# A change to a kernel

A Trainium2 kernel in raw Bass. Each change is traced through the code before it is run; then its result is given, and at the end why.

## The inputs

From the reference program:

~~~python
D_MODEL = 1024
BATCH = 1
SEQ = 256
DEPTH = 2
DEC_BATCH = 8
DEC_SEQ = 1
PAST_LEN = 1024
PAGE_SIZE = 128
PLE_DIM = 256
SSD_EXPAND = 2
SSD_D_INNER = SSD_EXPAND * D_MODEL
SSD_HEADDIM = 64
SSD_HEADS = SSD_D_INNER // SSD_HEADDIM
SSD_GROUPS = 4
SSD_HPG = SSD_HEADS // SSD_GROUPS
SSD_STATE = 128
SSD_CONV = 4
SSD_CHUNK = 128
SSD_CONV_DIM = SSD_D_INNER + 2 * SSD_GROUPS * SSD_STATE
SSD_IN_DIM = SSD_D_INNER + SSD_CONV_DIM + SSD_HEADS
NSA_HEADS = 16
NSA_KV_HEADS = 4
NSA_REP = NSA_HEADS // NSA_KV_HEADS
NSA_HEAD_DIM = D_MODEL // NSA_HEADS
NSA_BLOCK = 64
NSA_TOP_BLOCKS = 16
NSA_WINDOW = 512
NSA_QBLK = 16
NSA_KV_SLOTS = 4
NSA_IN_DIM = NSA_HEADS * NSA_HEAD_DIM + 6 * NSA_KV_HEADS * NSA_HEAD_DIM + 3 * NSA_HEADS
N_EXPERTS = 16
N_EXPERT_GROUPS = 4
EXPERTS_PER_GROUP = N_EXPERTS // N_EXPERT_GROUPS
MOE_TOP_K = 2
D_FF_EXPERT = 512
N_SSD_LAYERS = (DEPTH + 1) // 2
N_NSA_LAYERS = DEPTH // 2
DEEPNORM_ALPHA = (2.0 * DEPTH) ** 0.25
LN_EPS = 1e-5
~~~

The reference program's inputs, by name, type and shape:

~~~text
x_prompt: float32 [1, 256, 1024]
x_sample: float32 [8, 1, 1024]
state_ssm: float32 [1, 8, 32, 64, 128]
state_conv: float32 [1, 8, 3, 3072]
cache_kv: float32 [1, 80, 128, 4, 4, 64]
cache_win: float32 [1, 8, 512, 2, 4, 64]
page_table: int32 [8, 8]
p_prompt: float32 [2, 1, 256, 256]
p_sample: float32 [2, 8, 1, 256]
ssd_w_in: float32 [1, 1024, 5152]
ssd_conv_w: float32 [1, 4, 3072]
ssd_conv_b: float32 [1, 3072]
ssd_dt_bias: float32 [1, 32]
ssd_a_log: float32 [1, 32]
ssd_d: float32 [1, 32]
ssd_norm_g: float32 [1, 2048]
ssd_w_out: float32 [1, 2048, 1024]
nsa_w_in: float32 [1, 1024, 2608]
nsa_pos_w: float32 [1, 2, 64, 4]
nsa_w_out: float32 [1, 1024, 1024]
ln1_g: float32 [2, 1024]
ln1_b: float32 [2, 1024]
ln2_g: float32 [2, 1024]
ln2_b: float32 [2, 1024]
router_w: float32 [1024, 16]
router_bias: float32 [16]
moe_w_gate: float32 [2, 16, 1024, 512]
moe_w_up: float32 [2, 16, 1024, 512]
moe_w_down: float32 [2, 16, 512, 1024]
ple_proj: float32 [2, 256, 1024]
ple_gate: float32 [2, 1024, 1024]
~~~

## The kernel

This version passes the check below. Parts that the changes do not touch are left out, as marked.

~~~python
from contextlib import ExitStack
import numpy as np
import concourse.bass as bass
from concourse import mybir
F32 = mybir.dt.float32
I32 = mybir.dt.int32
ALU = mybir.AluOpType
ACT = mybir.ActivationFunctionType
AX = mybir.AxisListType
P = 128
D = 1024
KD = D // P
SEQ = 256
DB = 8
T = SEQ + DB
# ... lines 16 to 19 left out
JC = CD // P
AH, AKV, REP, BLK, WIN, PAST, PAGE = 16, 4, 4, 64, 512, 1024, 128
NPG = PAST // PAGE
NBP = PAST // BLK
QS = 64 ** -0.5
KVT = 6 * AKV * 64 // P
NE, FF, EG = 16, 512, 4
# ... lines 27 to 30 left out
class Chain:
    def __init__(self, sem):
        self.sem, self.n = sem, 0
# ... lines 34 to 37 left out
def trunk(nc, I, O):
    root = ExitStack()
    with root:
        def sem(name):
            return root.enter_context(nc.semaphore(name))
        def keep(name, shape, dt=F32):
            return root.enter_context(nc.sbuf_tensor(name, shape, dt))
        ring = keep("expert_ring", [P, 2, 3 * CH])
        ring_b, ring_c = keep("expert_ring_b", [P, 2 * KD * T]), keep("expert_ring_c", [P, CH])
        mixed = keep("gates_and_hidden", [P, NE // 2 * T + 2 * FF])
        xT = keep("xT", [P, KD, T])
        ident = keep("ident", [P, P])
        ones = keep("ones", [P, P])
        m384 = keep("m384", [P, 3 * P])
        lnp = keep("lnp", [P, 2, 4, KD])
        rw = keep("router_w", [P, KD, NE])
        rbias = keep("router_bias", [P, NE])
        epst = keep("eps", [P, 1])
# ... lines 56 to 62 left out
        dve_step, act_step, pool_step = (Chain(sem(n)) for n in ("dve_step", "act_step", "pool_step"))
# ... lines 64 to 74 left out
        proj_done, proj_taken = sem("proj_done"), sem("proj_taken")
        x_rows = [nc.dram_tensor(f"x_rows{L}", [T, D], F32, kind="Internal").ap() for L in range(2)]
        def load_unit(sp, L, n, dst, part=slice(0, CH)):
            i, r = n // 6, n % 6
            src = I[("moe_w_gate", "moe_w_up", "moe_w_down")[r // 2]][NE * L + 2 * i + r % 2] if i < NE // 2 else I["ple_gate"][2 * L + r]
# ... lines 80 to 86 left out
        ld_cmp, c_used = [sem(f"ld_cmp{n}") for n in range(3)], sem("c_used")
# ... lines 88 to 94 left out
        def cmp_multiply(eng, b, a):
            x = cmp_buffer(b)[:, :, a, :].rearrange("p n (c l) -> p n c l", l=BLK)
            return eng.tensor_tensor(x, x, wb[:, a:a + 1, :].unsqueeze(1).to_broadcast([P, NPG, 2, BLK]), ALU.mult)
# ... lines 98 to 106 stand in the diff
        over_sems = [[sem(f"over{L}_{n}") for n in ("ld", "dve", "pe", "act")] for L in range(2)]
        win_out = sem("win_out")
        ssd_sems = []
# ... lines 110 to 112 left out
        with ExitStack() as ssd:
            def sb(name, shape, dt=F32):
                return ssd.enter_context(nc.sbuf_tensor(name, shape, dt))
# ... lines 116 to 143 left out
            early = mixed[:, 0:12 * P]
# ... lines 145 to 161 left out
            pt = [ssd.enter_context(nc.psum_tensor(f"ss{i}", [P, 512], F32)) for i in range(8)]
# ... lines 163 to 169 left out
            o_done, o_taken, d0, t0 = proj_done, proj_taken, JC + 1, 2 * JC + 1
            taken = lambda m: 2 * m + 1
# ... lines 172 to 193 left out
            with nc.Block() as block:
# ... lines 195 to 298 left out
                def _(pool):
# ... lines 300 to 325 left out
                    pool.wait_ge(s_sq, 1)
                    s = zs[:, :, SEQ:T].rearrange("p (g a) t -> p g a t", a=4)
                    pool_step(pool, G.tensor_tensor(s[:, :, 0:2], s[:, :, 0:2], s[:, :, 2:4], ALU.add))
                    G.tensor_tensor(s[:, :, 0], s[:, :, 0], s[:, :, 1], ALU.add).then_inc(s_sum, 1)
                    add_squares(2)
# ... lines 331 to 336 stand in the diff
                    def silu(m):
                        act.wait_ge(conv_done, m)
                        A(cv[:, conv_at[m - 1], :], cacc[:, m % 2, :], ACT.Silu).then_inc(silu_done, 1)
                    def take_z(j):
                        act.wait_ge(z_done, j + 1)
                        A(zs[:, j, :], z_bank[:, 0:T], ACT.Copy).then_inc(z_taken, 1)
# ... lines 343 to 430 left out
                def _(pe):
                    tr, mm = nc.tensor.transpose, nc.tensor.matmul
                    tri = m384[:, 0:P]
# ... lines 434 to 508 left out
                    def y_pair(j):
# ... lines 510 to 516 left out
                        for s in range(2):
                            h, half = 2 * j + s, 64 * s
                            mm(yb[half:half + 64, P:SEQ], xd[:, 1, h * HD:(h + 1) * HD], mm_[:, h % 4, SEQ:3 * P], start=False, stop=True,
                               skip_group_check=True).then_inc(y_done, 1)
# ... lines 521 to 618 left out
                def _(dve):
# ... lines 620 to 771 left out
                    dve_step(dve, V.reciprocal(wst[:], wst[:]))
                    V.tensor_tensor(wb[:], wb[:], wst[:].unsqueeze(2).to_broadcast([P, 4, BLK]), ALU.mult)
                    for m in range(KD):
                        dve.wait_ge(o_done, d0 + m + 1)
# ... lines 776 to 837 stand in the diff
            r_log, r_sig, r_turn, r_gate, r_rank, r_slots, r_xtr, r_xtok, r_idx, r_tok, r_rows, r_got, r_over, r_evac, r_row0, r_row1 = router_sems
            gathered, packed, gu_half, gu_done, silu_ok, hid_ok, turned, ht_ok, down_done, ys_ok, sc_done, acc_ok = moe_sems
            tile3 = [(0, P), (P, P), (SEQ, DB)]
            NF, NP2 = FF // P, NE // 2
            n1, n2, n8 = NP2 * L, 2 * NP2 * L, 8 * NP2 * L
            with ExitStack() as st:
                def sb(name, shape, dt=F32):
                    return st.enter_context(nc.sbuf_tensor(f"{name}{L}", shape, dt))
                ple = sb("ple_projected", [P, KD, T])
                acc = sb("acc", [P, KD, T])
# ... lines 848 to 850 left out
                gto = sb("gates_over", [NE, T])
# ... lines 852 to 854 left out
                xg = sb("x_packed", [P, KD, 2 * CAP])
                sg = sb("silu_gate", [P, FF])
                sel, cmp5, eq5, rank, insel, gs, best = (
                    sb("sel", [P, 3, NE]), sb("cmp", [P, 3, EG, EG, EG]), sb("eq", [P, 3, EG, EG, EG]),
                    sb("rank", [P, 3, NE]), sb("insel", [P, 3, NE]), sb("gs", [P, 3, EG]), sb("best", [P, 3, EG]))
                score, wsum, slot, gover, cmax = sb("score", [P, 3, NE]), sb("wsum", [P, 3]), sb("slot", [P, 3, NE]), sb("gover", [P, 3, NE]), sb("cmax", [1, 1])
# ... lines 861 to 867 stand in the diff
                ohid = over[:, 3 * T:(3 + NF) * T].rearrange("p (f t) -> p f t", f=NF)
                rs, sgm = sgt[:, 0:2, :], sgt[:, 2:4, :]
                gb = [st.enter_context(nc.psum_tensor(f"mg{L}{n}", [P, 512], F32)) for n in range(2)]
# ... lines 871 to 887 stand in the diff
                    n = eng.value_load(most[0:1, 0:1], min_val=0, max_val=T)
                    with eng.If(n > CAP):
                        if first is not None:
                            first()
# ... lines 892 to 895 left out
                with nc.Block() as block:
                    @block.sync
                    def _(sp):
# ... lines 899 to 916 left out
                        def over_load(e):
                            sp.wait_ge(o_dve, NDV * e + 1)
                            for w, name in enumerate(("moe_w_gate", "moe_w_up", "moe_w_down")):
                                src = I[name][bass.ds(NE * L + e, 1)].rearrange("a p n -> (a p) n")
# ... lines 921 to 925 left out
                        if L == 0:
                            load_cmp(sp, 0, page)
                            sp.wait_ge(sc_done, n8 + 8 * NP2)
# ... lines 929 to 932 left out
                        if out is not None:
                            for m in range(0, KD, 2):
                                sp.wait_ge(e_out, KD * L + m + 2)
                                store(sp, out[:, m:m + 2, :], xT[:, m:m + 2, :])
                    @block.tensor
                    def _(pe):
                        tr, mm = nc.tensor.transpose, nc.tensor.matmul
# ... lines 940 to 1006 stand in the diff
                            for q, (t0, n) in enumerate(tile3):
# ... lines 1008 to 1014 stand in the diff
                                for k in range(4):
                                    last = tr(gb[a][:, k * P:(k + 1) * P], xrow[:, i % 2, (4 * a + k) * P:(4 * a + k + 1) * P], ident[:])
                                last.then_inc(gathered, 1)
# ... lines 1018 to 1056 left out
                        def down(i):
                            pe.wait_ge(ht_ok, n1 + i + 1)
                            if i >= 1:
                                pe.wait_ge(ys_ok, n2 + 2 * i)
                            for s in range(2):
                                landed(6 * i + 4 + s)
                            for a in range(2):
                                for k in range(NF):
                                    for s in range(2):
                                        o = k * D + a * 512
                                        last = mm(ob[2 + a][s * CAP:(s + 1) * CAP, :], ht[:, k, s * CAP:(s + 1) * CAP], unit(6 * i + 4 + s)[:, o:o + 512],
                                                  start=k == 0, stop=k == NF - 1)
# ... lines 1069 to 1079 stand in the diff
                                scatter(i - 1)
                            up(i)
                            if i == 0:
# ... lines 1083 to 1086 left out
                            if i < NP2 - 2:
                                slot_token(i + 2, 1, ob[1], T)
                                slot_token(i + 2, 2, ob[1], T).then_inc(r_idx, 1)
# ... lines 1090 to 1111 left out
                        for m in range(KD):
# ... lines 1113 to 1123 left out
                            if m == 0:
                                pe.wait_ge(ln_total, L + 1)
                                mm(hb[0][:, 0:T], ones[:], rs[:, 0, :], start=True, stop=True).then_inc(s_mean, 1)
                            if m == 2:
                                pe.wait_ge(ln_squares, L + 1)
                                mm(hb[1][:, 0:T], ones[:], rs[:, 1, :], start=True, stop=True).then_inc(s_var, 1)
                    @block.scalar
                    def _(act):
                        A_ = nc.scalar.activation
# ... lines 1133 to 1160 stand in the diff
                                act.wait_ge(hid_ok, n1 + i)
                            A_(sg[:], hb[0][:], ACT.Silu).then_inc(silu_ok, 1)
                            if i == 0:
# ... lines 1164 to 1168 left out
                            A_(ht[:].rearrange("p f c -> p (f c)"), ob[0][:], ACT.Copy).then_inc(ht_ok, 1)
# ... lines 1170 to 1186 left out
                        for k in range(KD):
                            act.wait_ge(s_cent, KD * ln_b.use + k + 1)
                            A_(xT[:, k, :], acc[:, k, :], ACT.Square).then_inc(s_sq, 1)
                        act.wait_ge(s_var, ln_b.use + 1)
                        A_(rs[:, 1, :], hb[1][:, 0:T], ACT.Sqrt, scale=1.0 / D, bias=epst[:, 0:1]).then_inc(s_sqrt, 1)
                        A_(sg[0:1, FF - 1:FF], epst[0:1, 0:1], ACT.Sigmoid)
                        for m in range(KD):
                            act.wait_ge(e_evac, KD * L + m + 1)
                            if m >= 2:
                                act.wait_ge(e_out, KD * L + m - 1)
                            A_(sgm[:, m % 2, :], gate_ev[:, m % 2, 0:T], ACT.Sigmoid, bias=gate_ev[:, m % 2, T:T + 1]).then_inc(e_sig, 1)
                            act.wait_ge(s_rs, KD * ln_b.use + m + 1)
# ... lines 1199 to 1211 stand in the diff
                            a = acc[:, 0, :] if k == 1 else rs[:, 0, :]
                            if k < KD - 1:
                                pool_step(pool, G.tensor_tensor(rs[:, 0, :], a, acc[:, k, :], ALU.add))
                            else:
                                G.tensor_tensor(rs[:, 0, :], a, acc[:, k, :], ALU.add).then_inc(ln_total, 1)
                        for k in range(1, KD):
                            pool.wait_ge(s_sq, KD * ln_b.use + k + 1)
                            a = xT[:, 0, :] if k == 1 else rs[:, 1, :]
                            if k < KD - 1:
# ... lines 1221 to 1251 stand in the diff
                        dve_step(dve, V.tensor_scalar(insel[:], rank[:], 1.5, None, ALU.is_lt))
                        dve_step(dve, V.tensor_tensor(rank[:], sel[:], insel[:], ALU.mult))
                        dve_step(dve, V.tensor_reduce(gs[:].rearrange("p q g -> p (q g)"), rank[:].rearrange("p q (g j) -> p (q g) j", j=EG), AX.X, ALU.add))
# ... lines 1255 to 1263 left out
                        V.tensor_tensor(i3, i3, best[:].rearrange("p q g -> p (q g)").unsqueeze(2).to_broadcast([P, 3 * EG, EG]), ALU.mult).then_inc(r_gate, 1)
                        dve.wait_ge(r_gate, 2 * L + 1)
                        dve_step(dve, V.tensor_tensor(rank[:], insel[:], score[:], ALU.mult))
                        dve_step(dve, V.tensor_reduce(wsum[:], rank[:], AX.X, ALU.add))
# ... lines 1268 to 1274 stand in the diff
                        dve_step(dve, i1)
                        def onehot(e0, e1):
                            for q0, q1, n in ((0, 2, P), (2, 3, DB)):
                                V.tensor_tensor(sel1[0:n, q0:q1, e0 * CAP:e1 * CAP].rearrange("p q (e c) -> p q e c", c=CAP),
                                                slot[0:n, q0:q1, e0:e1].unsqueeze(3).to_broadcast([n, q1 - q0, e1 - e0, CAP]),
                                                iota64[0:n, :].unsqueeze(1).unsqueeze(1).to_broadcast([n, q1 - q0, e1 - e0, CAP]), ALU.is_equal).then_inc(r_slots, 1)
                        def slot_gates(i, n, bank, at):
                            V.tensor_copy(idxi[:, i:i + n], bank[:, at:at + 17 * n].rearrange("p (i c) -> p i c", c=17)[:, :, 0]).then_inc(r_tok, 1)
                            V.tensor_copy(idxf[:, i:i + n], bank[:, at:at + 17 * n].rearrange("p (i c) -> p i c", c=17)[:, :, 0])
                            for h in range(2):
                                r = slice(64 * h, 64 * h + 64)
                                i1 = V.tensor_copy(gcol[r, i:i + n], bank[r, at + 1 + 2 * i:at + 1 + 2 * i + 19 * n].rearrange("p (i c) -> p i c", c=19)[:, :, h])
                            dve_step(dve, i1)
                        def scatter_gates(i):
                            return V.tensor_scalar(sgt[:, i, :], iotaT[:], idxf[:, i:i + 1], gcol[:, i:i + 1], ALU.is_equal, ALU.mult)
                        onehot(0, 2)
                        onehot(2, 4)
# ... lines 1292 to 1307 stand in the diff
                                dve.wait_ge(sc_done, n8 + 8 * i + d + 1)
                                if i >= 1:
                                    dve.wait_ge(acc_ok, n8 + 8 * (i - 1) + d + 1)
                                V.tensor_tensor(acc[:, d, :], acc[:, d, :], sc_bank[d % 4][:, 0:T], ALU.add).then_inc(acc_ok, 1)
                        for i in range(NP2):
                            if i >= 1:
                                add(i - 1)
                            dve.wait_ge(silu_ok, n1 + i + 1)
                            dve.wait_ge(gu_done, n2 + 2 * i + 2)
                            if i >= 1:
# ... lines 1318 to 1324 stand in the diff
                            V.memset(gox, 0.0).then_inc(o_dve, 1)
                        def over_add(e):
                            dve.wait_ge(o_dve, NDV * e + 1)
                            V.tensor_scalar(gox, gto[:], ident[0:NE, bass.ds(e, 1)], None, ALU.mult).then_inc(o_dve, 1)
                            for f in range(NF):
                                dve.wait_ge(o_act, NF * e + f + 1)
                                V.tensor_tensor(ohu, hb[1][:, 0:T], osg, ALU.mult).then_inc(o_dve, 1)
                                dve.wait_ge(o_dve, NDV * e + 3 + 2 * f)
                                V.tensor_tensor(ohid[:, f, :], gb[0][:, 0:T], ohu, ALU.mult).then_inc(o_dve, 1)
# ... lines 1334 to 1341 left out
                        V.memset(cmax[:], 0.0).then_inc(r_over, 1)
                        add(NP2 - 1)
                        dve.wait_ge(s_mean, ln_b.use + 1)
                        dve_step(dve, V.tensor_scalar(rs[:, 0, :], hb[0][:, 0:T], 1.0 / D, None, ALU.mult))
                        for k in range(KD):
                            dve.wait_ge(s_gc, KD * ln_b.use + k + 1)
                            V.tensor_tensor(acc[:, k, :], acc[:, k, :], rs[:, 0, :], ALU.subtract).then_inc(s_cent, 1)
                        if L == 0:
                            dve.wait_ge(ld_cmp[cmp_slot(0)], 16 * NPG)
                            for a in range(4):
                                i1 = cmp_multiply(V, 0, a)
# ... lines 1353 to 1359 stand in the diff
                            dve_step(dve, V.tensor_tensor(sgm[:, m % 2, :], sgm[:, m % 2, :], ple[:, m, :], ALU.mult))
                            dve.wait_ge(s_out, KD * ln_b.use + m + 1)
                            V.tensor_tensor(xT[:, m, :], sgm[:, m % 2, :], acc[:, m, :], ALU.add).then_inc(e_out, 1)
                        for m in range(KD):
# ... lines 1364 to 1368 left out
                            V.scalar_tensor_tensor(ev[:, 0:T], rs[:, 0, :], ev[:, T + 1:T + 2], ev[:, 0:T], ALU.mult, ALU.add).then_inc(e_evac, 1)
# ... lines 1370 to 1373 left out
        with ExitStack() as nsa:
            def sb(name, shape, dt=F32):
                return nsa.enter_context(nc.sbuf_tensor(name, shape, dt))
# ... lines 1377 to 1402 left out
            sc, pcn, nb, tmp = sb("s_cmp", [P, NBP]), sb("p_cmp", [P, NBP]), sb("block_bias", [P, NBP]), sb("imp_tmp", [P, NBP])
# ... lines 1404 to 1417 left out
            tile_done, tile_taken, d0, t0 = proj_done, proj_taken, JC + 1 + KD, 2 * JC + 1 + KD
            o_done, o_taken = proj_done, proj_taken
            od0, ot0 = (n + JC + 2 * KD + KVT + 2 for n in (0, JC))
# ... lines 1421 to 1428 left out
            score_done, soft_done, ex_done, wgt_ok, scaled, tr_ok, pts_ok, pv_ok, ot_ok = (
# ... lines 1430 to 1437 left out
            def load_kv(sp, j, page):
                s = KV_SLOT[j]
                for g in range(4):
                    if j < 4:
                        b, table, first = 2 * g + j % 2, "ksel_pages", 4 * (j // 2)
# ... lines 1443 to 1448 left out
                    else:
                        b, table, first = 2 * g + (j - 6) // 3, "vsel_pages", 4 * ((j - 6) % 3)
                    for q in range(4):
                        src = I[table][bass.ds(page[b * NPG + first + q], 1)].rearrange("a p c -> (a p) c")
                        sp.dma_start(kv_buf[s][:, (4 * g + q) * 256:(4 * g + q + 1) * 256], src).then_inc(ld_kv[s], 16)
            with nc.Block() as block:
# ... lines 1455 to 1511 left out
                def _(pool):
# ... lines 1513 to 1516 left out
                            cmp_multiply(nc.gpsimd, b, a).then_inc(c_mult, 1)
                    for u in range(NU):
                        pool.wait_ge(wgt_ok, u + 1)
# ... lines 1520 to 1525 stand in the diff
                    for m in range(NT):
                        c, s = m // 4, (m // 4) % 2
                        if m % 4 == 0:
                            pe.wait_ge(ld_chunk[s], n_base[s] + 16 * (c // 2 + 1))
                        if m >= 8:
                            pe.wait_ge(tile_taken, t0 + m - 7)
# ... lines 1532 to 1536 left out
                    def score(pair):
# ... lines 1538 to 1555 left out
                    def values(pair):
                        i, v = pair // 2, pair % 2
                        ob = pt[4 + i % 2]
# ... lines 1559 to 1568 left out
                        for half in range(2):
                            vw = slice(v * 256 + (2 * (i // 4) + half) * 64, v * 256 + (2 * (i // 4) + half) * 64 + 64)
                            mm(ob[64 * half:64 * half + 64, P:SEQ], vtok[:, 1, vw], pts[:, half, SEQ:3 * P], start=False, stop=v == 1,
                               skip_group_check=True).then_inc(pv_ok, 1)
# ... lines 1573 to 1740 left out
                def _(act):
                    A_ = nc.scalar.activation
# ... lines 1743 to 2006 left out
    tri = (r[:, None] <= r[None, :]).astype(np.float32)
# ... lines 2008 to 2033 left out
def kernel(x_prompt, x_sample, state_ssm, state_conv, cache_kv, cache_win, page_table, p_prompt, p_sample,
# ... lines 2035 to 2083 left out
    I = {n: nc.dram_tensor("in_" + n, a.shape, mybir.dt.from_np(a.dtype), kind="ExternalInput").ap() for n, a in ins.items()}
# ... lines 2085 to 2098 left out
~~~

## The check

Each version is built for the chip and then run in the instruction-level simulator with its race detector on. The run must end, and the outputs must be finite and agree with the reference within bounds. A version can fail by a data race, a semaphore race, a deadlock, NaN or inf, wrong values, a read of memory that it has not written, or a refusal by the build. The simulator fills memory that was never written with NaN and refuses most reads of bytes that still belong to an earlier tile.

## Change 1, to the kernel above

~~~diff
--- before.py
+++ after.py
@@ -98,9 +98,15 @@
         def cmp_sum(eng, b, a):
             x = cmp_buffer(b)[:, :, a, :].rearrange("p n (c l) -> p n c l", l=BLK)
             return eng.tensor_reduce(kcd[:, a, b, :].rearrange("p (n c) -> p n c", c=2), x, AX.X, ALU.add)
+        tile_sum = mixed[:, T:2 * T]
+        def add_tiles(pool, taken):
+            for m in range(1, KD - 1):
+                pool.wait_ge(proj_taken, taken + m + 1)
+                pool_step(pool, nc.gpsimd.tensor_tensor(tile_sum, xT[:, 0, :] if m == 1 else tile_sum, xT[:, m, :], ALU.add))
         def unit_value(L, n):
             return 16 * (L * 8 + n // 8 + 1 + (n >= 8)) if n % 8 < 2 else 16 * (L * 6 + n // 8 + 1)
         ln_sems = [sem("ln_" + n) for n in ("mean", "cent", "sq", "var", "sqrt", "norm", "scaled", "out")]
+        a_small, a_taken = sem("a_small"), sem("a_small_taken")
         ln_total, ln_squares, ln_inv = [sem("ln_" + n) for n in ("total", "squares", "inv")]
         router_sems = [sem("r_" + n) for n in ("log", "sig", "turn", "gate", "rank", "slots", "xtr", "xtok", "idx", "tok", "rows", "got", "over", "evac", "row0", "row1")]
         moe_sems = [sem("m_" + n) for n in ("gather", "packed", "gate_half", "gate_up", "silu", "hid", "turned", "ht", "down", "ys", "scatter", "acc")]
@@ -331,6 +337,7 @@
                     to_end(3)
                     gate(3)
                     add_squares(3)
+                    add_tiles(pool, t0)
                 @block.scalar
                 def _(act):
                     A = nc.scalar.activation
@@ -776,62 +783,11 @@
                         V.scalar_tensor_tensor(xT[:, m, :], xT[:, m, :], ALPHA, o_bank[m][:, 0:T], ALU.mult, ALU.add).then_inc(o_taken, 1)
         nc.clear_and_free_semaphores(ssd_sems)
         class Norm:
-            def __init__(self, L, which, src, sq, rs, pm, pv, sc):
-                self.src, self.sq, self.rs, self.pm, self.pv, self.sc = src, sq, rs, pm, pv, sc
+            def __init__(self, L, which):
                 self.use = 2 * L + which
                 self.g, self.b = lnp[:, L, 2 * which, :], lnp[:, L, 2 * which + 1, :]
-            def pe(self, pe, ready=None, between=None):
-                s_mean, s_cent, s_sq, s_var, s_sqrt, s_rs, s_gc, s_out = ln_sems
-                for k in range(KD):
-                    if ready is not None:
-                        ready(k)
-                    last = nc.tensor.matmul(self.pm[:, 0:T], ones[:], self.src[:, k, :], start=k == 0, stop=k == KD - 1)
-                last.then_inc(s_mean, 1)
-                if between is not None:
-                    between()
-                for k in range(KD):
-                    pe.wait_ge(s_sq, KD * self.use + k + 1)
-                    last = nc.tensor.matmul(self.pv[:, 0:T], ones[:], self.sq[:, k, :], start=k == 0, stop=k == KD - 1)
-                last.then_inc(s_var, 1)
-            def act(self, act, sigmoid_table, first=None, between=None):
-                s_mean, s_cent, s_sq, s_var, s_sqrt, s_rs, s_gc, s_out = ln_sems
-                for k in range(KD):
-                    act.wait_ge(s_cent, KD * self.use + k + 1)
-                    nc.scalar.activation(self.sq[:, k, :], self.src[:, k, :], ACT.Square).then_inc(s_sq, 1)
-                act.wait_ge(s_var, self.use + 1)
-                nc.scalar.activation(self.rs[:, 1, :], self.pv[:, 0:T], ACT.Sqrt, scale=1.0 / D, bias=epst[:, 0:1]).then_inc(s_sqrt, 1)
-                nc.scalar.activation(sigmoid_table, epst[0:1, 0:1], ACT.Sigmoid)
-                if first is not None:
-                    first()
-                for k in range(KD):
-                    if k == 3 and between is not None:
-                        between()
-                    act.wait_ge(s_rs, KD * self.use + k + 1)
-                    nc.scalar.activation(self.src[:, k, :], self.src[:, k, :], ACT.Identity, scale=self.g[:, k:k + 1], bias=self.b[:, k:k + 1]).then_inc(s_out, 1)
-            def dve(self, dve, between=None):
-                s_mean, s_cent, s_sq, s_var, s_sqrt, s_rs, s_gc, s_out = ln_sems
-                V = nc.vector
-                V.tensor_copy(self.sc[:, 0:KD, T:T + 1], self.b.unsqueeze(2))
-                V.memset(self.sc[:, KD, T:T + 1], 1.0)
-                dve.wait_ge(s_mean, self.use + 1)
-                dve_step(dve, V.tensor_scalar(self.rs[:, 0, :], self.pm[:, 0:T], 1.0 / D, None, ALU.mult))
-                for k in range(KD):
-                    V.tensor_tensor(self.src[:, k, :], self.src[:, k, :], self.rs[:, 0, :], ALU.subtract).then_inc(s_cent, 1)
-                for k in range(KD):
-                    dve.wait_ge(s_cent, KD * self.use + k + 1)
-                    V.tensor_scalar(self.sc[:, k, 0:T], self.src[:, k, :], self.g[:, k:k + 1], None, ALU.mult).then_inc(s_gc, 1)
-                dve.wait_ge(s_sqrt, self.use + 1)
-                dve_step(dve, V.reciprocal(self.sc[:, KD, 0:T], self.rs[:, 1, :]))
-                dve.wait_ge(s_sq, KD * self.use + KD)
-                dve.wait_ge(s_gc, KD * self.use + KD)
-                for k in range(KD):
-                    V.tensor_tensor(self.src[:, k, :], self.src[:, k, :], self.sc[:, KD, 0:T], ALU.mult).then_inc(s_rs, 1)
-                    if k == KD // 2 - 1 and between is not None:
-                        between()
             def scaled_ready(self, eng, k):
                 eng.wait_ge(ln_sems[-2], KD * self.use + k + 1)
-            def out_ready(self, eng, k):
-                eng.wait_ge(ln_sems[-1], KD * self.use + k + 1)
         CAP = 64
         def tail(L, out=None):
             ld_p, e_done, e_sig, e_out, e_proj, e_pre, e_evac = ple_sems
@@ -861,7 +817,6 @@
                 route = sb("token_and_gates", [P, 3, 1 + NE])
                 sel1 = sb("slot_onehot", [P, 3, NE * CAP])
                 idxf, idxi, gcol = sb("slot_token", [P, NP2]), sb("slot_token_int", [P, NP2], I32), sb("slot_gate", [P, NP2])
-                scT = sg[0:NE, 0:T]
                 xtok = [xrow[:, 0, :], xrow[:, 1, :], ys[:]]
                 over = xrow[:].rearrange("p a b -> p (a b)")
                 osg, ohu, gox = over[:, 0:T], over[:, T:2 * T], over[0:NE, 2 * T:3 * T]
@@ -871,17 +826,21 @@
                 hb = [st.enter_context(nc.psum_tensor(f"mh{L}{n}", [P, 512], F32)) for n in range(2)]
                 ob = [st.enter_context(nc.psum_tensor(f"mo{L}{n}", [P, 512], F32)) for n in range(4)]
                 scaled = sel1[:].rearrange("p q s -> p (q s)")[:, 0:(KD + 1) * (T + 2)].rearrange("p (k t) -> p k t", k=KD + 1)
-                log_ev = sg[0:NE, 0:T + 1]
+                log_ev = sg[:, 0:T]
                 gate_ev = xg[:].rearrange("p k c -> p (k c)")[:, 0:2 * (T + 2)].rearrange("p (a t) -> p a t", a=2)
                 gate_bank = [ob[2], ob[3], ob[0], gb[0], ob[1], gb[1]]
                 s_mean, s_cent, s_sq, s_var, s_sqrt, s_rs, s_gc, s_out = ln_sems
-                ln_a = Norm(L, 0, xT, acc, rs, gb[0], gb[1], scaled)
-                ln_b = Norm(L, 1, acc, xT, rs, hb[0], hb[1], scaled)
+                ln_a, ln_b = Norm(L, 0), Norm(L, 1)
+                ua = ln_a.use
+                early = sel1[:].rearrange("p q s -> p (q s)")
+                rwg = early[:, 0:KD * 32].rearrange("p (k e) -> p k e", k=KD)
+                fold, bias_row, rtok = early[:, 256:256 + 32], early[:, 288:288 + NE], early[:, 320:323]
+                logit = early[:, 336:336 + 3 * NE].rearrange("p (q e) -> p q e", q=3)
                 unit = lambda n: ring[:, (n % 8) // 3, ((n % 8) % 3) * CH:((n % 8) % 3 + 1) * CH] if n % 8 < 6 else (ring_b[:, 0:CH], ring_c[:])[n % 8 - 6]
                 row = [r_row0, r_row1]
-                xtr_bank = [gb[0], gb[1], ob[0], ob[1], gb[0], gb[1]]
+                xtr_bank = [gb[0], ob[0], ob[1], gb[1], gb[0], ob[0]]
                 sc_bank = [ob[0], gb[0], ob[1], gb[1]]
-                p_bank = [ob[n] for n in (0, 1, 2, 3, 2, 3, 2, 3)]
+                p_bank = [ob[2 + n % 2] for n in range(KD)]
                 o_ld, o_dve, o_pe, o_act = over_sems[L]
                 NPE, NDV = 1 + NF + KD, 1 + 2 * NF + KD
                 def overflow(eng, body, first=None, last=None):
@@ -940,67 +899,66 @@
                         def project(m):
                             if m == 0:
                                 pe.wait_ge(ld_p, 32 * L + 32)
-                            if m >= 4:
+                                pe.wait_ge(a_taken, 2 * L + 2)
+                            if m >= 2:
                                 pe.wait_ge(e_pre, KD * L + m - 1)
                             for k in range(2):
                                 last = mm(p_bank[m][:, 0:T], wple[:, k, m * P:(m + 1) * P], pT[:, k, :], start=k == 0, stop=k == 1)
                             last.then_inc(e_proj, 1)
-                        ln_a.pe(pe, between=lambda: project(0))
+                        mm(gb[0][:, 0:T], ones[:], tile_sum, start=True, stop=False)
+                        mm(gb[0][:, 0:T], ones[:], xT[:, KD - 1, :], start=False, stop=True).then_inc(s_mean, 1)
                         for k in range(KD):
-                            ln_a.scaled_ready(pe, k)
-                            last = mm(hb[0][0:NE, 0:T + 1], rw[:, k, :], scaled[:, k, 0:T + 1], start=k == 0, stop=k == KD - 1)
+                            last = mm(ob[3][:, 0:NE], ln_a.b[:, k:k + 1].to_broadcast([P, P]), rw[:, k, :], start=k == 0, stop=k == KD - 1)
+                        last.then_inc(a_small, 1)
+                        for k in range(KD):
+                            pe.wait_ge(s_sq, KD * ua + k + 1)
+                            last = mm(gb[1][:, 0:T], ones[:], acc[:, k, :], start=k == 0, stop=k == KD - 1)
+                        last.then_inc(s_var, 1)
+                        pe.wait_ge(s_gc, KD * (ua + 1))
+                        for k in range(KD):
+                            c = slice(32 * (k % 4), 32 * (k % 4) + 32)
+                            last = mm(hb[0][c, 0:T], rwg[:, k, :], xT[:, k, :], start=k < 4, stop=k >= 4, skip_group_check=True)
                         last.then_inc(r_log, 1)
+                        pe.wait_ge(s_sqrt, ua + 1)
+                        for q, (t0, n) in enumerate(tile3):
+                            last = tr(ob[2][0:n, q:q + 1], rs[0:1, 1, t0:t0 + n], ident[0:1, 0:1])
+                        last.then_inc(a_small, 1)
+                        pe.wait_ge(r_evac, L + 1)
+                        for q, (t0, n) in enumerate(tile3):
+                            last = mm(hb[1][0:n, q * NE:(q + 1) * NE], log_ev[:, t0:t0 + n], fold[:, 0:NE], start=True, stop=True)
+                        last.then_inc(r_turn, 1)
                         def turn_x(c):
                             t0, n = tile3[c // 2]
                             if c >= 4:
                                 pe.wait_ge(r_xtok, 6 * L + c - 3)
-                            elif c >= 2:
-                                pe.wait_ge(e_pre, KD * L + c - 1)
-                            ln_a.out_ready(pe, 4 * (c % 2) + 3)
                             for a in range(4):
                                 last = tr(xtr_bank[c][0:n, a * P:(a + 1) * P], xT[:, 4 * (c % 2) + a, t0:t0 + n], ident[:])
                             last.then_inc(r_xtr, 1)
-                        project(1)
-                        pe.wait_ge(r_sig, L + 1)
-                        for q, (t0, n) in enumerate(tile3):
-                            last = tr(hb[1][0:n, q * NE:(q + 1) * NE], scT[:, t0:t0 + n], ident[0:NE, 0:NE])
-                        last.then_inc(r_turn, 1)
-                        project(2)
-                        project(3)
-                        turn_x(0)
-                        turn_x(1)
-                        for c in range(2, 6):
+                        for c in range(6):
                             turn_x(c)
-                        project(4)
                         pe.wait_ge(r_gate, 2 * L + 1)
                         tri = m384[:, 0:P]
                         for q, (t0, n) in enumerate(tile3):
                             for p in range(q):
                                 mm(hb[0][0:n, q * NE:(q + 1) * NE], ones[:, 0:n], insel[:, p, :], start=p == 0, stop=False)
-                            mm(hb[0][0:n, q * NE:(q + 1) * NE], tri[0:n, 0:n], insel[0:n, q, :], start=q == 0, stop=True)
+                            last = mm(hb[0][0:n, q * NE:(q + 1) * NE], tri[0:n, 0:n], insel[0:n, q, :], start=q == 0, stop=True)
+                        last.then_inc(r_rank, 1)
                         for q, (t0, n) in enumerate(tile3):
-                            last = mm(hb[0][:, 3 * NE:4 * NE], ones[0:n, :], insel[0:n, q, :], start=q == 0, stop=q == 2)
+                            last = mm(hb[1][:, 0:NE], ones[0:n, :], insel[0:n, q, :], start=q == 0, stop=q == 2)
                         last.then_inc(r_rank, 1)
                         def slot_token(i, q, bank, at):
                             n = tile3[q][1]
                             return mm(bank[:, at:at + 1 + NE], sel1[0:n, q, i * P:(i + 1) * P], route[0:n, q, :], start=q == 0, stop=q == 2)
-                        project(5)
-                        project(6)
-                        project(7)
-                        pe.wait_ge(r_slots, 6 * L + 2)
+                        project(0)
+                        pe.wait_ge(r_gate, 2 * L + 2)
                         pe.wait_ge(r_xtok, 6 * L + 6)
-                        for a in range(2):
-                            for k in range(4):
-                                d = 4 * a + k
-                                for q, (t0, n) in enumerate(tile3):
-                                    last = mm(gb[a][:, k * P:(k + 1) * P], xtok[q][0:n, d * P:(d + 1) * P], sel1[0:n, q, 0:P], start=q == 0, stop=q == 2)
-                            last.then_inc(gathered, 1)
-                        pe.wait_ge(r_gate, 2 * L + 2)
-                        pe.wait_ge(r_slots, 6 * L + 4)
                         for i in range(2):
+                            pe.wait_ge(r_slots, 6 * L + 2 * i + 2)
                             for q in range(3):
-                                last = slot_token(i, q, ob[0], i * (1 + NE))
-                        last.then_inc(r_idx, 1)
+                                last = slot_token(i, q, ob[i], 0)
+                            last.then_inc(r_idx, 1)
+                        for m in range(1, KD):
+                            project(m)
                         def gates_over():
                             pe.wait_ge(e_pre, KD * (L + 1))
                             pe.wait_ge(r_over, 2 * L + 1)
@@ -1008,7 +966,7 @@
                                 last = tr(ob[2][0:NE, t0:t0 + n], gover[0:n, q, :], ident[0:n, 0:n])
                             last.then_inc(r_got, 1)
                         def turn_rows(i):
-                            pe.wait_ge(row[i % 2], 16 * (4 * L + i // 2 + 1 if i % 2 else 3 * L + i // 2))
+                            pe.wait_ge(row[i % 2], 16 * (4 * L + i // 2 + 1))
                             for a in range(2):
                                 if i >= 2:
                                     pe.wait_ge(acc_ok, n8 + 8 * (i - 2) + 6 + 2 * a)
@@ -1069,11 +1027,12 @@
                             last.then_inc(down_done, 1)
                         def scatter(i):
                             pe.wait_ge(ys_ok, n2 + 2 * i + 2)
-                            pe.wait_ge(r_tok, 14 * L + min(2 * i + 4, 14))
+                            pe.wait_ge(r_tok, 15 * L + min(2 * i + 5, 15))
                             for d in range(KD):
                                 if 8 * i + d >= 4:
                                     pe.wait_ge(acc_ok, n8 + 8 * i + d - 3)
                                 mm(sc_bank[d % 4][:, 0:T], ys[:, d * P:(d + 1) * P], sgt[:, i, :], start=True, stop=True).then_inc(sc_done, 1)
+                        turn_rows(0)
                         for i in range(NP2):
                             gate(i)
                             if i >= 1:
@@ -1133,28 +1092,35 @@
                         def take_projected(m):
                             act.wait_ge(e_proj, KD * L + m + 1)
                             A_(ple[:, m, :], p_bank[m][:, 0:T], ACT.Copy).then_inc(e_pre, 1)
-                        def score_sigmoid():
-                            act.wait_ge(r_evac, L + 1)
-                            A_(scT, log_ev[:, 0:T], ACT.Sigmoid, bias=log_ev[:, T:T + 1]).then_inc(r_sig, 1)
-                        ln_a.act(act, sg[0:1, FF - 1:FF], lambda: take_projected(0), score_sigmoid)
-                        for m in range(1, 4):
-                            take_projected(m)
+                        for k in range(KD):
+                            act.wait_ge(s_cent, KD * ua + k + 1)
+                            A_(acc[:, k, :], xT[:, k, :], ACT.Square, scale=1.0 / 32).then_inc(s_sq, 1)
+                        act.wait_ge(s_var, ua + 1)
+                        A_(rs[:, 1, :], gb[1][:, 0:T], ACT.Sqrt, bias=epst[:, 0:1]).then_inc(s_sqrt, 1)
+                        A_(gto[0:1, 0:1], epst[0:1, 0:1], ACT.Sigmoid)
+                        act.wait_ge(a_taken, 2 * L + 2)
+                        A_(score[:], logit, ACT.Sigmoid).then_inc(r_sig, 1)
                         for c in range(6):
                             t0, n = tile3[c // 2]
                             act.wait_ge(r_xtr, 6 * L + c + 1)
-                            A_(xtok[c // 2][0:n, (c % 2) * 512:(c % 2 + 1) * 512], xtr_bank[c][0:n, :], ACT.Copy).then_inc(r_xtok, 1)
+                            A_(xtok[c // 2][0:n, (c % 2) * 512:(c % 2 + 1) * 512], xtr_bank[c][0:n, :], ACT.Copy, scale=rtok[0:n, c // 2:c // 2 + 1]).then_inc(r_xtok, 1)
                             if c % 2 == 1:
                                 act.wait_ge(r_xtok, 6 * L + c + 1)
                                 act.dma_start(x_rows[L][t0:t0 + n, :], xtok[c // 2][0:n, :]).then_inc(r_rows, 16)
-                        for m in range(4, KD):
+                        for m in range(KD):
                             take_projected(m)
                         def pack(i):
                             for a in range(2):
                                 act.wait_ge(gathered, n2 + 2 * i + a + 1)
                                 if i >= 1:
                                     act.wait_ge(gu_done, n2 + 2 * i)
-                                A_(xg[:, 4 * a:4 * a + 4, :].rearrange("p k c -> p (k c)"), gb[a][:], ACT.Copy).then_inc(packed, 1)
+                                for k in range(4 * a, 4 * a + 4):
+                                    last = A_(xg[:, k, :], gb[a][:, (k % 4) * P:(k % 4 + 1) * P], ACT.Identity, scale=ln_a.g[:, k:k + 1], bias=ln_a.b[:, k:k + 1])
+                                last.then_inc(packed, 1)
                         pack(0)
+                        for k in range(KD):
+                            act.wait_ge(s_rs, KD * ua + k + 1)
+                            A_(xT[:, k, :], xT[:, k, :], ACT.Identity, scale=ln_a.g[:, k:k + 1], bias=ln_a.b[:, k:k + 1]).then_inc(s_out, 1)
                         for i in range(NP2):
                             act.wait_ge(gu_done, n2 + 2 * i + 1)
                             if i >= 1:
@@ -1199,13 +1165,19 @@
                             A_(acc[:, m, :], acc[:, m, :], ACT.Identity, scale=ln_b.g[:, m:m + 1], bias=ln_b.b[:, m:m + 1]).then_inc(s_out, 1)
                     @block.gpsimd
                     def _(pool):
-                        for i in range(1, NP2):
-                            pool.wait_ge(r_tok, 14 * L + (1 if i == 1 else 2 * (i - 2) + 3))
-                            if i == 1:
+                        for i in range(NP2):
+                            pool.wait_ge(r_tok, 15 * L + (i + 1 if i < 2 else 2 * i))
+                            if i == 0:
                                 pool.wait_ge(r_rows, 48 * (L + 1))
-                            pool.wait_ge(gathered, n2 + max(2, 2 * i - 2))
+                            if i >= 2:
+                                pool.wait_ge(gathered, n2 + 2 * i - 2)
                             nc.gpsimd.indirect_dma_start(xrow[:, i % 2, :], None, x_rows[L][:, :],
                                                          bass.IndirectOffsetOnAxis(idxi[:, i:i + 1], 0)).then_inc(row[i % 2], 16)
+                            if i == 1:
+                                pool.wait_ge(r_xtr, 6 * L + 6)
+                                pool.wait_ge(ln_inv, 2 * L + 1)
+                                for k in range(KD):
+                                    nc.gpsimd.tensor_tensor(xT[:, k, :], xT[:, k, :], rs[:, 1, :], ALU.mult).then_inc(s_rs, 1)
                         G = nc.gpsimd
                         for k in range(1, KD):
                             pool.wait_ge(acc_ok, n8 + 8 * (NP2 - 1) + k + 1)
@@ -1221,31 +1193,40 @@
                                 pool_step(pool, G.tensor_tensor(rs[:, 1, :], a, xT[:, k, :], ALU.add))
                             else:
                                 G.tensor_tensor(rs[:, 1, :], a, xT[:, k, :], ALU.add).then_inc(ln_squares, 1)
-                        pool.wait_ge(ln_inv, L + 1)
+                        pool.wait_ge(ln_inv, 2 * L + 2)
                         for k in range(KD):
                             G.tensor_tensor(acc[:, k, :], acc[:, k, :], scaled[:, KD, 0:T], ALU.mult).then_inc(s_rs, 1)
                     @block.vector
                     def _(dve):
                         V = nc.vector
-                        V.memset(sel[:], 0.5)
-                        V.memset(score[:], 0.5)
+                        V.memset(logit, 0.0)
                         V.tensor_copy(route[:, :, 0:1], tokid[:].unsqueeze(2))
-                        def scale_logits():
-                            dve.wait_ge(r_log, L + 1)
-                            V.tensor_tensor(log_ev, hb[0][0:NE, 0:T + 1], scaled[0:NE, KD, 0:T + 1], ALU.mult).then_inc(r_evac, 1)
-                        ln_a.dve(dve, scale_logits)
+                        dve_step(dve, V.memset(rwg, 0.0))
+                        V.tensor_tensor(rwg[:, :, 0:NE], rw[:], ln_a.g.unsqueeze(2).to_broadcast([P, KD, NE]), ALU.mult)
+                        V.tensor_reduce(fold, ident[:].rearrange("p (r e) -> p e r", e=32), AX.X, ALU.add).then_inc(s_gc, KD)
+                        dve.wait_ge(s_mean, ua + 1)
+                        dve_step(dve, V.tensor_scalar(rs[:, 0, :], gb[0][:, 0:T], 1.0 / D, None, ALU.mult))
+                        for k in range(KD):
+                            V.tensor_tensor(xT[:, k, :], xT[:, k, :], rs[:, 0, :], ALU.subtract).then_inc(s_cent, 1)
+                        dve.wait_ge(a_small, 2 * L + 1)
+                        V.tensor_copy(bias_row, ob[3][:, 0:NE]).then_inc(a_taken, 1)
+                        dve.wait_ge(r_log, L + 1)
+                        V.tensor_copy(log_ev, hb[0][:, 0:T]).then_inc(r_evac, 1)
+                        dve.wait_ge(a_small, 2 * L + 2)
+                        V.reciprocal(rtok[0:DB, 2:3], ob[2][0:DB, 2:3])
+                        dve_step(dve, V.reciprocal(rtok[:, 0:2], ob[2][:, 0:2]))
                         dve.wait_ge(r_turn, L + 1)
-                        V.tensor_tensor(sel[:, 0:2, :], hb[1][:, 0:2 * NE].rearrange("p (q e) -> p q e", q=2), rbias[:].unsqueeze(1).to_broadcast([P, 2, NE]), ALU.add)
-                        dve_step(dve, V.tensor_tensor(sel[0:DB, 2, :], hb[1][0:DB, 2 * NE:3 * NE], rbias[0:DB, :], ALU.add))
+                        for q, (t0, n) in enumerate(tile3):
+                            last = V.scalar_tensor_tensor(logit[0:n, q, :], hb[1][0:n, q * NE:(q + 1) * NE], rtok[0:n, q:q + 1], bias_row[0:n, :], ALU.mult, ALU.add)
+                        last.then_inc(a_taken, 1)
+                        dve.wait_ge(r_sig, L + 1)
+                        dve_step(dve, V.tensor_tensor(sel[:], score[:], rbias[:].unsqueeze(1).to_broadcast([P, 3, NE]), ALU.add))
                         low = lower4[:].unsqueeze(1).to_broadcast([P, 3 * EG, EG, EG])
                         c4, e4 = (t[:].rearrange("p q g j i -> p (q g) j i") for t in (cmp5, eq5))
                         s3 = sel[:].rearrange("p q (g j) -> p (q g) j", j=EG)
                         si, sj = s3.unsqueeze(2).to_broadcast([P, 3 * EG, EG, EG]), s3.unsqueeze(3).to_broadcast([P, 3 * EG, EG, EG])
                         V.tensor_tensor(c4, si, sj, ALU.is_gt)
-                        i1 = V.tensor_tensor(e4, si, sj, ALU.is_equal)
-                        V.tensor_copy(score[:, 0:2, :], hb[1][:, 0:2 * NE].rearrange("p (q e) -> p q e", q=2))
-                        V.tensor_copy(score[0:DB, 2, :], hb[1][0:DB, 2 * NE:3 * NE])
-                        dve_step(dve, i1)
+                        dve_step(dve, V.tensor_tensor(e4, si, sj, ALU.is_equal))
                         dve_step(dve, V.tensor_tensor(e4, e4, low, ALU.mult))
                         dve_step(dve, V.tensor_tensor(c4, c4, e4, ALU.add))
                         dve_step(dve, V.tensor_reduce(rank[:].rearrange("p q (g j) -> p (q g) j", j=EG), c4, AX.X, ALU.add))
@@ -1268,7 +1249,7 @@
                         dve_step(dve, V.reciprocal(wsum[:], wsum[:]))
                         gates = route[:, :, 1:1 + NE]
                         V.tensor_tensor(gates, rank[:], wsum[:].unsqueeze(2).to_broadcast([P, 3, NE]), ALU.mult).then_inc(r_gate, 1)
-                        dve.wait_ge(r_rank, L + 1)
+                        dve.wait_ge(r_rank, 2 * L + 1)
                         for q0, q1, n in ((0, 2, P), (2, 3, DB)):
                             pk = hb[0][0:n, q0 * NE:q1 * NE].rearrange("p (q e) -> p q e", e=NE)
                             i1 = V.tensor_tensor(slot[0:n, q0:q1, :], pk, insel[0:n, q0:q1, :], ALU.mult)
@@ -1292,16 +1273,20 @@
                         for q0, q1, n in ((0, 2, P), (2, 3, DB)):
                             pk = hb[0][0:n, q0 * NE:q1 * NE].rearrange("p (q e) -> p q e", e=NE)
                             i1 = V.tensor_scalar(gover[0:n, q0:q1, :], pk, CAP + 0.5, None, ALU.is_gt)
-                        dve_step(dve, V.tensor_reduce(cmax[:], hb[0][0:1, 3 * NE:4 * NE], AX.X, ALU.max))
+                        dve.wait_ge(r_rank, 2 * L + 2)
+                        dve_step(dve, V.tensor_reduce(cmax[:], hb[1][0:1, 0:NE], AX.X, ALU.max))
                         V.tensor_copy(most[:], cmax[:])
                         dve.wait_ge(r_gate, 2 * L + 2)
                         V.tensor_tensor(gover[:, 0:2, :], gover[:, 0:2, :], gates[:, 0:2, :], ALU.mult)
                         V.tensor_tensor(gover[0:DB, 2, :], gover[0:DB, 2, :], gates[0:DB, 2, :], ALU.mult).then_inc(r_over, 1)
-                        dve.wait_ge(r_idx, 7 * L + 1)
-                        slot_gates(0, 2, ob[0], 0)
+                        for i in range(2):
+                            dve.wait_ge(r_idx, 8 * L + i + 1)
+                            slot_gates(i, 1, ob[i], 0)
+                        V.reciprocal(rs[:, 1, :], rs[:, 1, :]).then_inc(ln_inv, 1)
                         scatter_gates(0)
                         scatter_gates(1).then_inc(r_tok, 1)
                         onehot(4, NE)
+                        dve.wait_ge(s_out, KD * (ua + 1))
                         dve_step(dve, V.tensor_scalar(acc[:], xT[:], ALPHA, None, ALU.mult))
                         def add(i):
                             for d in range(KD):
@@ -1318,7 +1303,7 @@
                                 dve.wait_ge(turned, n1 + i)
                             V.tensor_tensor(hid[:], hb[1][:], sg[:], ALU.mult).then_inc(hid_ok, 1)
                             if i < NP2 - 2:
-                                dve.wait_ge(r_idx, 7 * L + i + 2)
+                                dve.wait_ge(r_idx, 8 * L + i + 3)
                                 slot_gates(i + 2, 1, ob[1], T)
                                 scatter_gates(i + 2).then_inc(r_tok, 1)
                         def zero_row():
@@ -1353,7 +1338,7 @@
                             dve_step(dve, i1)
                         dve.wait_ge(s_sqrt, ln_b.use + 1)
                         V.reciprocal(scaled[:, KD, 0:T], rs[:, 1, :]).then_inc(ln_inv, 1)
-                        dve.wait_ge(ln_inv, L + 1)
+                        dve.wait_ge(ln_inv, 2 * L + 2)
                         dve_step(dve, V.tensor_tensor(rs[:, 0, :], rs[:, 0, :], scaled[:, KD, 0:T], ALU.mult))
                         def finish(m):
                             dve.wait_ge(e_sig, KD * L + m + 1)
@@ -1520,6 +1505,7 @@
                         s = sbuf[:, u % 6, :]
                         nc.gpsimd.tensor_scalar(s[:, 0:P], s[:, 0:P], wgt[:, u % 6, 0:1], None, ALU.mult).then_inc(scaled, 1)
                         nc.gpsimd.tensor_scalar(s[:, P:3 * P], s[:, P:3 * P], wgt[:, u % 6, 1:2], None, ALU.mult).then_inc(scaled, 1)
+                    add_tiles(pool, ot0)
                 @block.tensor
                 def _(pe):
                     tr, mm = nc.tensor.transpose, nc.tensor.matmul
~~~

### Trace

1. The diff, hunk by hunk.
 - Setup: adds `tile_sum = mixed[:, T:2 * T]`, `add_tiles`, and semaphores `a_small` and `a_taken`.
 - SSD pool: `add_tiles(pool, t0)`. NSA pool: `add_tiles(pool, ot0)`.
 - `Norm`: loses `pe`, `act`, `dve` and `out_ready`.
 - `tail` aliases: `scT` goes; `log_ev` becomes `sg[:, 0:T]`; `rwg`, `fold`, `bias_row`, `rtok` and `logit` are placed in `sel1`; `xtr_bank` and `p_bank` are remapped.
 - PE: the mean comes from `tile_sum` plus tile 7; router logits go to four quadrants of `hb[0]`; the deviation is transposed into `ob[2]`; pair 0 is gathered by DMA; `r_rank` is split in two; `r_idx` is 8 per layer.
 - ACT: scaled Square, Sqrt, sigmoid on `logit`, `rtok` scale on `xtok`, g and b applied in `pack`, then the affine of `xT`.
 - Pool: gathers for i = 0..7, then a multiply of `xT` by `rs[:, 1, :]`; `ln_inv` thresholds are 2 per layer.
 - DVE: folded weights, logits, the reciprocal into `rs[:, 1, :]`, a wait on `s_out`; `r_tok` is 15 per layer.

2. `add_tiles` runs m = 1..6. m = 1 waits `taken + 2`, so tiles 0 and 1 are present. m = 6 waits `taken + 7`. Each add goes through `pool_step`, so the running sum is ordered with itself. Tile 7 is added on PE by `mm(gb[0][:, 0:T], ones[:], xT[:, KD - 1, :], start=False, stop=True)`. The sum covers all eight tiles. Most other uses of `mixed` in those blocks (`early` covers columns 0..1535) lie in lines left out.

3. Does the first write to `rs[:, 1, :]` hit PE's read of `tile_sum`? `rs` is `sgt[:, 0:2, :]`. The definition of `sgt` is left out; its size suggests the front of `mixed`, which would make the two coincide. ACT writes the row only after `act.wait_ge(s_var, ua + 1)`, raised by a matmul issued after the mean pair. The Trainium skill's TensorE page states that matmuls complete in program order, so this closes.

4. Folded logits. k = 0 writes partitions 0..31 with start true; k = 4 adds to the same quadrant with start false; k = 3 and 7 use 96..127. The PSUM page clears bits per bank and quadrant, so the four groups are independent. `fold[p, e]` sums `ident[p, 32r + e]`, which gives p mod 32 = e. `log_ev` transposed times `fold[:, 0:NE]` therefore adds the four quadrants. `rwg` columns 16..31 are zero from the memset, which is completed by `dve_step` before the product.

5. The statistic. Square with scale 1/32 gives x²/1024; summed over 1024 features this is the variance. The transposes turn the deviation into [n, 1] columns of `ob[2]`, and `rtok` takes reciprocals. Only `rtok[0:DB, 2:3]` is written for the third tile, and only those rows are read.

6. Counts. `s_gc` gains 8 from the reduce at `ua = 0`, and PE waits for 8. With ln_b's eight, layer 1 reaches 24, matching `KD * (ua + 1)`. `a_small` and `a_taken` each gain 2 per layer. `r_idx` is 2 + 6 = 8. `r_tok` is 2 from `slot_gates`, 1 from `scatter_gates(1)`, then 2 for each of six trips: 15. `scatter(0)` waits for 5, reached in DVE trip 0. Pool waits 1, 2, 4, ..., 14 for its gathers. All agree.

7. PSUM reuse. `ob[2]` and `ob[3]` are rewritten by `project(0)` and `project(1)` after `a_taken` 2L+2, which follows DVE's reads. `xtr_bank` reuses `gb[0]` at c = 4 and `ob[0]` at c = 5, each after `r_xtok` for c - 4. `slot_token` into `ob[0]` and `ob[1]` follows `r_xtok` 6L+6. The second rank matmul writes `hb[1]` after `r_gate`, by which time the logits were read. These close.

8. Do the `sel1` aliases survive the one-hots? `onehot(0, 2)` and `onehot(2, 4)` write columns 0..255 of row 0 in flattened `sel1`, over `rwg`, which PE finished before `r_log`. `onehot(4, NE)` covers `rtok` and `logit`. It comes after `r_idx` 8L+2, and PE issues that only after `r_xtok` 6L+6, so ACT's scaled copies are done.

9. Now `rs[:, 1, :]` after the reciprocal. DVE issues:
 `V.reciprocal(rs[:, 1, :], rs[:, 1, :]).then_inc(ln_inv, 1)`
 `scatter_gates(0)`
 `scatter_gates(1).then_inc(r_tok, 1)`.
 The helper is `V.tensor_scalar(sgt[:, i, :], iotaT[:], idxf[:, i:i + 1], ...)`. Since `rs` is `sgt[:, 0:2, :]`, `sgt[:, 1, :]` is exactly `rs[:, 1, :]`. Both names appear in printed lines, so this alias does not depend on where `sgt` itself lies.

10. Who still reads that row? Pool, after the i = 1 gather, does `pool.wait_ge(ln_inv, 2 * L + 1)` and then eight times `tensor_tensor(xT[:, k, :], xT[:, k, :], rs[:, 1, :], ALU.mult).then_inc(s_rs, 1)`. It can start only once the reciprocal completes. DVE is then free to issue `scatter_gates(0)` and `scatter_gates(1)`.

11. Does any wait hold `scatter_gates(1)` until Pool is done? Between the reciprocal and that write DVE has none. The first later wait tied to Pool is `dve.wait_ge(s_out, KD * (ua + 1))`, placed after `onehot(4, NE)`. ACT's `s_out` does depend on `s_rs`, but it protects only the read of `xT`. The Pool wait on `r_tok` at i = 1 is 15L+2, met by `slot_gates` before the scatter. Nothing orders the write against the eight reads. DVE needs one short op before it reaches the row, while Pool has eight two-input ops over 264 columns, so the overlap is also likely in time, in both layers.

12. Would a cycle stop the kernel first? DVE's `ln_inv` needs `r_idx`, which PE gives after `r_xtok`. Pool then gives `s_rs`. ACT reaches the affine after `pack(0)`, which needs `row[0]` and `turn_rows(0)`, and neither depends on DVE's `s_out` wait. No cycle appears. The new operands (zero-step stationary, 32-partition output starts, `[1, n]` transposes) break no stated rule; Pool touches only SBUF.

13. Forecast. The certain fault is the unordered pair on `sgt[:, 1, :]`: DVE's `scatter_gates(1)` write against Pool's reads of the reciprocal. If it were not reported, `xT` would be scaled by one-hot gates, giving wrong values. The race detector should meet the unordered access first. The remaining uncertainty is in the lines left out.

Verdict before the run: it fails with a data race (chance of passing: 4 in 100).

### Result

The version failed with a data race.

~~~text
RaceCondition: Single-core race (core 0)
WRITE(gates_and_hidden) without proper synchronization with prior op WRITE(gates_and_hidden) which is DVE instruction #781, but this WRITE is only synchronized with DVE instructions through #780.
Prior Instruction I-4755 : DVE Reciprocal wait:S[dve_step]>=109 out=[dt.float32@gates_and_hidden_set+264:[[3136, 128], [1, 264]]] in=[dt.float32@gates_and_hidden_set+264:[[3136, 128], [1, 264]]]  update:S[ln_inv]++1
Current Instruction I-4757 : DVE TensorScalarPtr out=[dt.float32@gates_and_hidden_set+264:[[3136, 128], [1, 264]]] in=[dt.float32@token_numbers_set:[[264, 128], [1, 264]], dt.float32@slot_token0_set+1:[[8, 128], [1, 1]], dt.float32@slot_gate0_set+1:[[8, 128], [1, 1]]] op0=AluOpType.is_equal reverse0=False op1=AluOpType.mult reverse1=False apply_transpose=False is_tensor_scalar_addr=False is_scalar_tensor_tensor=False is_tensor_tensor_scan=False negate_second_output=False  update:S[r_tok]++1
~~~

## Trying a fix

Steps 9 to 11 found the fault. `gates_and_hidden_set+264` is `rs[:, 1, :]`; I-4755, DVE #781, is its reciprocal, and I-4757 is `scatter_gates(1)`, ordered only through #780. A repair that keeps both values in this row must put that write behind Pool's reads; the existing `s_out` wait does so and covers the reciprocal too.

~~~diff
--- before.py
+++ after.py
@@ -1284,9 +1284,9 @@
                             slot_gates(i, 1, ob[i], 0)
                         V.reciprocal(rs[:, 1, :], rs[:, 1, :]).then_inc(ln_inv, 1)
-                        scatter_gates(0)
-                        scatter_gates(1).then_inc(r_tok, 1)
                         onehot(4, NE)
                         dve.wait_ge(s_out, KD * (ua + 1))
                         dve_step(dve, V.tensor_scalar(acc[:], xT[:], ALPHA, None, ALU.mult))
+                        scatter_gates(0)
+                        scatter_gates(1).then_inc(r_tok, 1)
                         def add(i):
                             for d in range(KD):
~~~

The chain reciprocal, `ln_inv`, Pool, `s_rs`, ACT, `s_out`, DVE now precedes both scatter writes. Their `r_tok` increment keeps its place as the third of 15, and nothing before `s_out` needs it: Pool's first two gathers wait for counts 1 and 2. No count or space changes. The main risk is a second race hidden by the first, perhaps against a left-out line. Chance of passing: 76 in 100.

The patched version passed the check.

The run confirms that the order through `s_out` is enough for this check, which names no second fault; the patched version was not run on a chip. The patch cures the fault. It gives up the overlap of the two scatters with Pool's multiplies and ACT's affine. `scatter_gates(0)` writes row 0, which Pool does not read there, so it is held longer than that row needs. No other printed place shows the same slip.

## Why change 1 failed

The deciding rule is that, off TensorE (whose matmuls complete in program order), a same-engine overwrite needs the earlier write's completion to be observed, besides a wait on readers elsewhere. The first half comes from the message. For Pool's reads, which no run names, the Trainium skill's architecture page calls unsynchronised access by parallel engines a real hazard.

Before the change `ln_a` put its reciprocal in `scaled[:, KD, 0:T]` through `dve_step`, and DVE itself multiplied `xT` by it; Pool's printed lines read that row only for `ln_b`. A chip would likely scale `xT` by one-hot gates (not run).

The trace in hindsight. The forecast of a data race was right. Steps 9 to 11 decided it, with the right alias, offending write and missing wait, but paired with Pool's reads. Step 13 expected the detector to meet that pair first; the reported partner is DVE's own reciprocal, two instructions earlier. Step 11 saw that DVE has no wait there but did not test the two DVE writes against each other. Step 1 puts Pool's multiply after all eight gathers; in the diff it stands inside the loop, after the gather for i = 1, as step 10 says. Step 3 guessed that `sgt` lies at the front of `mixed`; the offset of 264, which is T, bears it out. The passing run of the patched version agrees with step 12 that waiting for `s_out` closes no cycle.

To carry over. When a change stores a value in a row that has a second name, list every later write under either name, and require that the waits, explicit drains or barriers before each such write cover both the storing instruction and all readers, even on the same engine (off TensorE).
